# A change to a kernel

A Trainium2 kernel in raw Bass. Each change is traced through the code before it is run; then its result is given, and at the end why.

## The inputs

From the reference program:

~~~python
D_MODEL = 2048
BATCH = 1
SEQ = 1024
DEPTH = 1
DEC_BATCH = 8
DEC_SEQ = 1
PAST_LEN = 1024
PAGE_SIZE = 128
N_META = 16
POOL_WINDOWS = (2, 4, 8, 16)
N_POOL_GROUPS = len(POOL_WINDOWS)
POOL_W = D_MODEL // 2
POOL_GROUP = POOL_W // N_POOL_GROUPS
POOL_PAD = max(POOL_WINDOWS) - 1
ATTN_W = D_MODEL // 2
HEAD_DIM = 128
N_HEADS = ATTN_W // HEAD_DIM
N_KV_HEADS = 2
GQA_GROUP = N_HEADS // N_KV_HEADS
N_IDX_HEADS = 16
IDX_DIM = 64
TOPK_MAX = 256
Q_BLOCK = 128
D_MIX = POOL_W + ATTN_W
SPLIT_WIDTHS = (POOL_W, POOL_W, N_HEADS * HEAD_DIM, N_KV_HEADS * HEAD_DIM, N_KV_HEADS * HEAD_DIM,
                ATTN_W, N_IDX_HEADS * IDX_DIM, IDX_DIM, N_IDX_HEADS)
D_IN_PROJ = sum(SPLIT_WIDTHS)
RMS_EPS = 1e-6
kernel_name = 'hymba_pool_dsa_alibi_step'
_drawn_inputs = setup_inputs
def setup_inputs(seed: int = 0) -> dict:
    key = jax.random.key(seed)
    ks = jax.random.split(key, 14)
    n_pages = PAST_LEN // PAGE_SIZE
    n_used = DEC_BATCH * n_pages
    n_phys = n_used + max(1, n_used // 4)
    nrm = jax.random.normal
    page_table = jax.random.permutation(ks[0], n_phys)[:n_used].reshape(DEC_BATCH, n_pages).astype(jnp.int32)
    return {
        'x_prompt': nrm(ks[1], (BATCH, SEQ, D_MODEL), jnp.float32),
        'x_sample': nrm(ks[2], (DEC_BATCH, DEC_SEQ, D_MODEL), jnp.float32),
        'cache_k': nrm(ks[3], (DEPTH, n_phys, PAGE_SIZE, N_KV_HEADS, HEAD_DIM), jnp.float32),
        'cache_v': nrm(ks[4], (DEPTH, n_phys, PAGE_SIZE, N_KV_HEADS, HEAD_DIM), jnp.float32),
        'cache_idx_k': nrm(ks[5], (DEPTH, n_phys, PAGE_SIZE, IDX_DIM), jnp.float32),
        'state_pool': nrm(ks[6], (DEPTH, DEC_BATCH, POOL_PAD, POOL_W), jnp.float32),
        'page_table': page_table,
        'meta_tokens': nrm(ks[7], (N_META, D_MODEL), jnp.float32),
        'norm_g': 1.0 + 0.1 * nrm(ks[8], (DEPTH, D_MODEL), jnp.float32),
        'w_in': nrm(ks[9], (DEPTH, D_MODEL, D_IN_PROJ), jnp.float32) * D_MODEL ** -0.5,
        'w_pool': nrm(ks[10], (DEPTH, N_POOL_GROUPS, POOL_GROUP, POOL_GROUP), jnp.float32) * POOL_GROUP ** -0.5,
        'pool_scale': 1.0 + 0.1 * nrm(ks[11], (DEPTH, POOL_W), jnp.float32),
        'w_out': nrm(ks[12], (DEPTH, D_MIX, D_MODEL), jnp.float32) * D_MIX ** -0.5,
        'final_norm_g': 1.0 + 0.1 * nrm(ks[13], (D_MODEL,), jnp.float32),
    }
def setup_inputs(seed=0):
    import zlib
    import numpy as np
    out = dict(_drawn_inputs(seed))
    spreads = {}
    factors = {}
    for name, (base, spread) in spreads.items():
        noise = np.random.default_rng([zlib.crc32(name.encode()), seed]).standard_normal(out[name].shape)
        drawn = base * np.exp(spread * noise) if base else spread * noise
        out[name] = jnp.asarray(drawn.astype(out[name].dtype))
    for name, factor in factors.items():
        out[name] = (out[name] * factor).astype(out[name].dtype)
    return out
~~~

## The kernel

This version passes the check below. Parts that the changes do not touch are left out, as marked.

~~~python
from contextlib import ExitStack
import concourse.bass as bass
import numpy as np
from concourse import mybir
F32 = mybir.dt.float32
F32R = mybir.dt.float32r
I32 = mybir.dt.int32
ALU = mybir.AluOpType
ACT = mybir.ActivationFunctionType
AX = mybir.AxisListType
D = 2048
META, SEQ, NSAMP = 16, 1024, 8
L = META + SEQ
T = L + NSAMP
NTILE = -(-T // 128)
TAIL = L - 128 * (NTILE - 1)
POOLW, GROUP, PAD = 1024, 256, 15
HEADS, KVH, HD = 8, 2, 128
IH, ID = 16, 64
PAST, PAGE, NPAGES = 1024, 128, 8
# ... lines 21 to 26 left out
KT = D // 128
HALF = KT // 2
NMAIN = C_QI // 128
NQI = IH * ID // 128
NOUT = D // 128
# ... lines 32 to 36 left out
BANK = 512
# ... lines 38 to 41 left out
NPROB = 3
FIRST_TOPK = TOPK // 128
TOPK_TILES = list(range(FIRST_TOPK, NTILE))
ROUNDS = TOPK // 8
def rows_of(i):
    return 128 if i < NTILE - 1 else TAIL
def cols_of(i):
# ... lines 49 to 58 stand in the diff
    p = np.arange(128)
    c[:, K_ID:K_ID + 128] = np.eye(128)
    c[:, K_S:K_S + L] = np.arange(L)[None]
    for i in range(NTILE):
# ... lines 63 to 69 stand in the diff
    for g in range(4):
        w = 2 << g
# ... lines 72 to 75 left out
def build(nc, io):
    xp, xs_, ck, cv, cik = (io[n] for n in ("x_prompt", "x_sample", "cache_k", "cache_v", "cache_idx_k"))
    state, ptab, meta = io["state_pool"], io["page_table"], io["meta_tokens"]
    norm_g, w_in, w_pool, pscale = io["norm_g"], io["w_in"], io["w_pool"], io["pool_scale"]
    w_out, fin_g, consts = io["w_out"], io["final_norm_g"], io["consts"]
    proj = nc.dram_tensor("proj_scratch", (DIN, T), F32, kind="Internal").ap()
    mixt = nc.dram_tensor("mix_scratch", (D, T), F32, kind="Internal").ap()
# ... lines 83 to 90 left out
    with ExitStack() as top:
        def sem(name):
            return top.enter_context(nc.semaphore(name))
        def sb(name, shape, dt=F32, ctx=top):
            return ctx.enter_context(nc.sbuf_tensor(name, shape, dt))
        ps = top.enter_context(nc.psum_tensor("ps", [128, 8, BANK], F32))
        psf = ps[:, :, :].rearrange("p b c -> p (b c)")
        cst = sb("cst", [128, K_S])
        ident = cst[:, K_ID:K_ID + 128]
        pages = sb("pages", [1, NSAMP * NPAGES], I32)
        with ExitStack() as c1:
            wslot = sb("wslot", [128, 4, NPAGES, KVH * HD], F32, c1)
        wraw = sb("wraw", [128, 4, HALF, 128])
# ... lines 104 to 109 stand in the diff
            pts = sb("pts", [128, 2, BANK], F32, c1)
            with ExitStack() as c2:
                vslot = sb("vslot", [128, 3, NPAGES, KVH * HD], F32, c2)
            qin = sb("qin", [128, 2, HEADS, 128], F32, c1)
# ... lines 114 to 129 stand in the diff
        with ExitStack() as c1:
            late = sb("late", [128, 2 * KT, T], F32, c1)
        ahi = sb("ahi", [128, KT, T], F32R)
        alo = sb("alo", [128, KT, T], F32R)
        with ExitStack() as c1:
# ... lines 135 to 140 left out
        stage = sb("stage", [128, 2, T])
        with ExitStack() as c1:
            with ExitStack() as c2:
                fh6 = sb("fh6", [128, 6, D], F32, c2)
            with ExitStack() as c2:
                orow = sb("orow", [128, 4, T], F32, c2)
# ... lines 147 to 171 left out
        with ExitStack() as c1:
# ... lines 173 to 177 left out
            pt = sb("pt", [128, 2, T], F32, c1)
            with ExitStack() as c2:
                pz = sb("pz", [128, 2, T], F32, c2)
            ulast = sb("ulast", [128, POOLW // 128, PAD + NSAMP], F32, c1)
# ... lines 182 to 187 stand in the diff
            osb = sb("osb", [128, 2, 4, 128], F32, c1)
            knew = sb("knew", [128, KVH, NSAMP], F32, c1)
# ... lines 190 to 202 stand in the diff
        SOFF = {i: sum(keys_of(j) for j in TOPK_TILES if j < i) for i in TOPK_TILES}
        vin = wraw[:, 0:2, :, :].rearrange("p g k n -> p g (k n)")
        relua = wraw[:, 2:4, :, :].rearrange("p g k n -> p (g k n)")
        def score_of(i):
            return score[:, SOFF[i]:SOFF[i] + keys_of(i)]
        S = {}
        for name in ("cst_in", "g_in", "x_in0", "x_in1", "x_in2", "x_sq", "x_rms", "x_sqrt", "x_scaled", "x_scaled_rest",
# ... lines 210 to 213 left out
                     "kvtok_kept0", "kvtok_kept1", "kv_out", "kv_turned", "gated", "o_stored0", "o_stored1",
                     "pv_mm", "vnew_in", "sv_used", "so_copied", "so_turned", "ck_in0", "ck_in1", "cv_in0", "cv_in1", "cv0_in4",
                     "cv0_in5", "cv0_in6", "cv0_in7", "cv1_in4", "cv1_in5", "cv1_in6", "cv1_in7",
                     "sgated", "os_stored", "o_in0", "o_in1", "o_in2", "o_in3", "o_hi", "o_lo",
# ... lines 218 to 225 stand in the diff
                     "wcol_in", "ikn_in", "maxed", "taken", "outs"):
            S[name] = sem(name)
        block = top.enter_context(nc.Block())
        B_MAIN = 1 + NQI
        B_OUT = B_MAIN + NMAIN
        WIDTH0 = ID + IH
        def parity(n):
            return 1 - n % 2
        def uses(n):
            return (n + 1) // 2 if n % 2 else n // 2 + 1
# ... lines 236 to 251 left out
        def load_block(q, n, src, width=128, i=None, guard=True):
            for s in range(2):
                load_half(q, n, s, src, width, 0 if i is None else i, guard)
# ... lines 255 to 263 left out
        def split_lo(dve, n, s, width=128, i=None):
            p = pair(n)
            add = 0 if i is None else 4 * i
# ... lines 267 to 362 left out
        def load_index_keys(q, j, half):
# ... lines 364 to 370 left out
            for b in range(2):
                for k, page in enumerate(page_ids(q, 2 * j + b, first, NPAGES // 2)):
                    q.dma_start((iload0, iload1)[j % 2][:, first + k, b, :], cik[0, bass.ds(page, 1), :, :].rearrange("o s d -> (o s) d")
                                ).then_inc(S[f"ik{half}_in{j % 2}"], 16)
# ... lines 375 to 377 left out
        def final_rows(t):
            if t < 6:
# ... lines 380 to 390 stand in the diff
                q.dma_start(dst[:, first + k, :], src[0, bass.ds(page, 1), :, :, :].rearrange("o s d e -> (o s) (d e)")
# ... lines 392 to 403 stand in the diff
        def quarter(i, r):
            nb = i + 1
            return range(r * nb // 4, (r + 1) * nb // 4)
        def evacuate(act, n, width=128, i=None, func=None, first=False, stored=True, scale=1.0):
# ... lines 408 to 410 left out
            if not first and stored:
                act.wait_ge(S[f"stored{p}"], 16 * (uses(n) - 1) + 16 * add1)
            f = func or ACT.Copy
            b = 3 * pair(n)
            if 1 <= n <= NQI:
                nc.scalar.activation(stage[:, p, RANKED:T].rearrange("p (c t) -> p c t", c=2),
                                     ps[:, b:b + 2, 0:RANKED_CHUNKS[0][1]], f, scale=scale).then_inc(S["evac"], 1)
# ... lines 418 to 424 left out
            nc.scalar.activation(stage[0:width, p, 700:T], ps[0:width, b + 2, 0:T - 700],
                                 f, scale=scale).then_inc(S["evac"], 1)
        def store_block(act, n, dst, width=128, i=None):
# ... lines 428 to 431 left out
            act.dma_start(dst[:, t0:T], stage[0:width, p, t0:T]).then_inc(S[f"stored{p}"], 16)
        ATILES = [8, 7, 6, 5, 4, 3, 2, 1, 0]
        AUNITS = [(i, g) for i in ATILES for g in range(KVH)]
        NHEAD = 4 * len(AUNITS)
        LAG = 7
        def back_blocks(k):
            if k < LAG or k >= NHEAD + LAG:
                return []
            v, r = divmod(k - LAG, 4)
            return [(v, j) for j in quarter(AUNITS[v][0], r)]
        def qbuf(u):
# ... lines 443 to 452 stand in the diff
            return sum(i + 1 for i, _ in AUNITS[:u])
        def dist_of(i):
            if i in SOFF:
                return score_of(i)
            return dist01[:, 128 * (i * (i + 1) // 2):128 * (i * (i + 1) // 2) + keys_of(i)]
        def page_ids(q, b, first=0, count=NPAGES):
            at = b * NPAGES + first
# ... lines 460 to 463 left out
        def _(sp):
            sp.dma_start(cst[:, :], consts[:, 0:K_S]).then_inc(S["cst_in"], 16)
# ... lines 466 to 580 left out
            for n in (B_OUT - 2, B_OUT - 1):
                sp.wait_ge(S[f"stored{parity(n)}"], 16 * uses(n))
# ... lines 583 to 586 left out
            for kv, name in ((0, "k"), (1, "v")):
                cols = slice(kv * KVH * HD, (kv + 1) * KVH * HD)
                sp.dma_start(io[f"new_{name}_prompt"][0, 0, 0:full].rearrange("(t p) g d -> p t (g d)", p=128),
                             kvtok[:, 0:NTILE - 1, cols]).then_inc(S["kv_out"], 16)
                sp.dma_start(io[f"new_{name}_prompt"][0, 0, full:L].rearrange("t g d -> t (g d)"),
                             kvtok[0:TAIL, NTILE - 1, cols]).then_inc(S["kv_out"], 16)
                sp.dma_start(io[f"new_{name}_sample"][0, :, 0].rearrange("b g d -> b (g d)"),
# ... lines 594 to 601 stand in the diff
                r = rows_of(i)
                sp.dma_start(mixt[POOLW + 512 * g:POOLW + 512 * g + 512, 128 * i:128 * i + r]
                             .rearrange("(h p) t -> p h t", p=128),
                             osb[:, u % 2, :, 0:r]).then_inc(S[f"o_stored{u % 2}"], 16)
                if g == 0 and u // KVH + 3 < NTILE:
# ... lines 607 to 628 stand in the diff
            for k in range(4, KT):
                if k == POOLW // 128:
                    with nc.allow_non_contiguous_dma(reason="32-byte rows"):
                        sp.wait_ge(S["sgated"], 1)
                        sp.dma_start(mixt[POOLW:D, L:T].rearrange("(h p) t -> p h t", p=128), osamp[:, :, :]
                                     ).then_inc(S["os_stored"], 16)
                    sp.wait_ge(S["os_stored"], 16)
# ... lines 636 to 642 stand in the diff
            for t in range(3):
                load_early_x(t)
            def load_late_x(u):
                c = slice(128 * (u % NOUT), 128 * (u % NOUT) + 128)
# ... lines 647 to 651 left out
                sp.dma_start(x[0:TAIL, 2, :], xp[0, SEQ - TAIL:SEQ, c]).then_inc(arrived, 16)
                sp.dma_start(x[TAIL:TAIL + NSAMP, 2, :], xs_[:, 0, c]).then_inc(arrived, 16)
# ... lines 654 to 675 left out
        def _(act):
# ... lines 677 to 683 left out
            for i in range(NTILE):
# ... lines 685 to 688 left out
                nc.scalar.activation(xsq[0:n, :], xt[0:n, i % 3, :], ACT.Square,
                                     accum_out=nst[0:n, 0, i:i + 1]).then_inc(S["x_sq"], 1)
# ... lines 691 to 848 left out
            for k in range(NHEAD + LAG):
# ... lines 850 to 861 left out
                if 1 <= k <= NHEAD:
# ... lines 863 to 867 left out
                    nc.scalar.activation(x, x, ACT.Exp, bias=ast[0:n, 0, u % NPROB, r:r + 1], scale=slope(h),
                                         accum_out=ast[0:n, 1, u % NPROB, r:r + 1]).then_inc(S["aexp"], 1)
                if k % 2 and 3 <= k < NHEAD + 2:
                    u, r = divmod(k - 2, 4)
                    n, w = rows_of(AUNITS[u][0]), keys_of(AUNITS[u][0])
# ... lines 873 to 910 stand in the diff
                act.wait_ge(S["w_used"], 2 * n + 2)
                if u < NOUT:
                    to, banks_ = stage[:, p, META:768].rearrange("p (c t) -> p c t", c=2), ps[:, b:b + 2, 0:376]
                else:
                    to, banks_ = stage[:, p, 0:T - 768], ps[:, b, 0:T - 768]
                nc.scalar.activation(to, banks_, ACT.Copy).then_inc(S["evac"], 1)
            square_count = [0]
            def squares(c, q, tiles):
                for t in tiles:
# ... lines 920 to 924 left out
                    nc.scalar.activation(ps[0:n, 2, :], final_rows(t)[0:n, q, :], ACT.Square,
                                         accum_out=fst[0:n, q, t:t + 1]).then_inc(S["squared"], 1)
# ... lines 927 to 969 left out
        def _(dve):
            tick = [0]
            def chain(ins):
                tick[0] += 1
                ins.then_inc(S["small"], 1)
                dve.wait_ge(S["small"], tick[0])
# ... lines 976 to 1149 left out
            def normalize(u, r):
# ... lines 1151 to 1153 left out
                inverse = nc.vector.reciprocal(ast[0:n, 2, u % NPROB, r:r + 1], ast[0:n, 1, u % NPROB, r:r + 1])
# ... lines 1155 to 1159 left out
                nc.vector.tensor_scalar(x, x, ast[0:n, 2, u % NPROB, r:r + 1], None, ALU.mult).then_inc(S["normed0"], 1)
# ... lines 1161 to 1173 left out
            for k in range(NHEAD):
# ... lines 1175 to 1178 left out
                if u >= NPROB and r == 0:
                    dve.wait_ge(S["p_turned"], blocks_to(u - NPROB + 1))
# ... lines 1181 to 1183 left out
                nc.vector.tensor_tensor_reduce(x, dist_of(i)[0:n, :], psf[0:n, o:o + w], 1.0, NEG_TAKEN, ALU.add,
                                               ALU.max, peak).then_inc(S["abias"], 1)
                dve.wait_ge(S["abias"], k + 1)
                nc.vector.tensor_scalar(peak, peak, -slope(4 * g + r), None, ALU.mult).then_inc(S["amax"], 1)
                if k >= 2:
                    normalize(*divmod(k - 2, 4))
                if g == KVH - 1 and r == 2 and u // KVH + 1 < NTILE:
# ... lines 1191 to 1237 stand in the diff
                dve.wait_ge(S["h_turned"], u + 1)
                if c == 0:
# ... lines 1240 to 1246 left out
                a, at = n // 4, slice(128 * (n % 4), 128 * (n % 4) + 128)
# ... lines 1248 to 1272 left out
            def scale(t, first, last):
# ... lines 1274 to 1306 left out
        def _(pe):
# ... lines 1308 to 1482 left out
            def scores(k):
# ... lines 1484 to 1491 left out
                pieces = banks(w) if o % BANK == 0 else [(BANK * b + w % BANK, BANK) for b in range(w // BANK)]
# ... lines 1493 to 1515 left out
            for k in range(NHEAD + LAG):
# ... lines 1517 to 1521 left out
                for v, j in back_blocks(k):
# ... lines 1523 to 1525 left out
                    if j == 0:
                        pe.wait_ge(S["normed0"], 2 * v + 2)
                        pe.wait_ge(S["normed1"], 2 * v + 2)
# ... lines 1529 to 1533 left out
                    last.then_inc(S["p_turned"], 1)
# ... lines 1535 to 1537 left out
                    t += 1
            if waiting:
# ... lines 1540 to 1604 stand in the diff
                if u == 0:
                    pe.wait_ge(S["sgated"], 1)
# ... lines 1607 to 1615 left out
            for u in range(UNITS):
                n = B_OUT + u
                pe.wait_ge(S["evac"], before(n) + 1)
                for s in range(2):
# ... lines 1620 to 1635 stand in the diff
        def _(pool):
            tick = [0]
            def chain(ins):
                tick[0] += 1
                ins.then_inc(S["pool_step"], 1)
                pool.wait_ge(S["pool_step"], tick[0])
            for i in range(NTILE):
# ... lines 1643 to 1649 left out
                nc.gpsimd.tensor_tensor(x, x, gb[0:n, DSPLIT:D], ALU.mult).then_inc(S["x_scaled_rest"], 1)
# ... lines 1651 to 1673 left out
            for g in range(POOLW // GROUP):
# ... lines 1675 to 1693 left out
                nc.gpsimd.tensor_tensor(pz[:, :, :], pz[:, :, :], pt[:, :, :], ALU.mult).then_inc(S["p_gated"], 1)
# ... lines 1695 to 1697 left out
            for t in range(FIRST_TOPK):
                pool.wait_ge(S["dist_made"], FIRST_TOPK)
                nc.gpsimd.affine_select(out=dist_of(t), in_=dist_of(t), compare_op=ALU.is_ge, fill=NEG_BIAS,
                                        base=128 * t, pattern=[[-1, keys_of(t)]], channel_multiplier=1
                                        ).then_inc(S["dist_masked"], 1)
            pool.wait_ge(S["kv_turned"], NTILE)
            pool.wait_ge(S["pages_in"], 16)
# ... lines 1705 to 1711 stand in the diff
                pool.wait_ge(S["squared"], 24 + 3 * (q + 1))
                for t in LATE_TILES:
                    n = cols_of(t)
                    x = final_rows(t)[0:n, q, :]
                    nc.gpsimd.tensor_tensor(x, x, fg[0:n, q, :], ALU.mult).then_inc(S["hg_made"], 1)
# ... lines 1717 to 1723 left out
def kernel(**inputs):
# ... lines 1725 to 1729 left out
    io = {n: nc.dram_tensor(n, a.shape, mybir.dt.from_np(a.dtype), kind="ExternalInput").ap()
          for n, a in arrays.items()}
    for n, shape in _OUTS:
        io[n] = nc.dram_tensor(n, shape, F32, kind="ExternalOutput").ap()
# ... lines 1734 to 1736 left out
~~~

## The check

Each version is built for the chip and then run in the instruction-level simulator with its race detector on. The run must end, and the outputs must be finite and agree with the reference within bounds. A version can fail by a data race, a semaphore race, a deadlock, NaN or inf, wrong values, a read of memory that it has not written, or a refusal by the build. The simulator fills memory that was never written with NaN and refuses most reads of bytes that still belong to an earlier tile.

## Change 1, to the kernel above

~~~diff
--- before.py
+++ after.py
@@ -49,10 +49,12 @@
     return 128 if i < NTILE - 1 else T - 128 * i
 def keys_of(i):
     return min(128 * (i + 1), L)
+def sample_row(b):
+    return 32 * (b % 4) + 8 * (b // 4)
 def banks(width):
     return [(c, min(BANK, width - c)) for c in range(0, width, BANK)]
 K_ID, K_TQ, K_ESEL, K_ONEB, K_SLOPE, K_TOKEN, K_CINV, K_STATE, K_S = np.cumsum(
-    [0, 128, NTILE, 64, 8, 1, TAIL, 4 * 16, 4 * 8]).tolist()
+    [0, 128, NTILE, 128, 8, 1, TAIL, 4 * 16, 4 * 8]).tolist()
 K_ALL = K_S + L
 def constants():
     c = np.zeros((128, K_ALL), np.float32)
@@ -63,7 +65,7 @@
         c[:, K_TQ + i] = -(128 * i + p)
     c[32:40, K_TQ + NTILE - 1] = -PAST
     for b in range(NSAMP):
-        c[32 + b, K_ESEL + 8 * b:K_ESEL + 8 * b + 8] = 1
+        c[32 + b, K_ESEL + sample_row(b):K_ESEL + sample_row(b) + 8] = 1
         c[16 * b:16 * b + 16, K_ONEB + b] = 1
     c[:, K_SLOPE] = 2.0 ** -(p % 8 + 1)
     c[p, K_TOKEN + p % TAIL] = 1
@@ -104,6 +106,8 @@
         whi = sb("whi", [128, 2, HALF, 128], F32R)
         wlo = sb("wlo", [128, 2, HALF, 128], F32R)
         with ExitStack() as c1:
+            with ExitStack() as c2:
+                skt1 = sb("skt1", [128, 4, PAST], F32, c2)
             akh = sb("akh", [128, KVH, L], F32R, c1)
             akl = sb("akl", [128, KVH, L], F32R, c1)
             kvtok = sb("kvtok", [128, NTILE, 2 * KVH * HD], F32, c1)
@@ -114,16 +118,15 @@
             qh = sb("qh", [128, 2, HEADS, 128], F32R, c1)
             ql = sb("ql", [128, 2, HEADS, 128], F32R, c1)
             slot = sb("slot", [128, 2, NPAGES, KVH * HD], F32, c1)
+            vnew0 = sb("vnew0", [1, NSAMP // 2 * KVH * HD], F32, c1)
             with ExitStack() as c2:
                 prob = sb("prob", [128, NPROB, 4, L], F32, c2)
             with ExitStack() as c2:
-                slot67 = sb("slot67", [128, 2, NPAGES, KVH * HD], F32, c2)
+                vslot67 = sb("vslot67", [128, 2, NPAGES, KVH * HD], F32, c2)
                 vslot3 = sb("vslot3", [128, NPAGES, KVH * HD], F32, c2)
-                skt = sb("skt", [128, 2, PAST], F32, c2)
-                qz = sb("qz", [128, NSAMP * KVH, 64], F32, c2)
-                sbias = sb("sbias", [64, PAST + 1], F32, c2)
-                sprob = sb("sprob", [64, PAST + 1], F32, c2)
-                spt = sb("spt", [128, NPAGES + 1, 64], F32, c2)
+                skt0 = sb("skt0", [128, 4, PAST], F32, c2)
+                sprob = sb("sprob", [128, PAST + 1], F32, c2)
+                spt = sb("spt", [128, NPAGES + 1, 128], F32, c2)
         with ExitStack() as c1:
             oparts = sb("oparts", [128, KT, 2, T], F32R, c1)
             ohi, olo = oparts[:, :, 0, :], oparts[:, :, 1, :]
@@ -182,6 +185,8 @@
             ulrow = sb("ulrow", [PAD + NSAMP, POOLW], F32, c1)
             strow = sb("strow", [NSAMP * PAD, POOLW], F32, c1)
         with ExitStack() as c1:
+            with ExitStack() as c2:
+                vnew1 = sb("vnew1", [1, NSAMP // 2 * KVH * HD], F32, c2)
             spos = sb("spos", [128, L], F32, c1)
             dist01 = sb("dist01", [128, 3 * 128], F32, c1)
             zin = sb("zin", [128, 2, HEADS, 128], F32, c1)
@@ -190,13 +195,11 @@
             qsamp = sb("qsamp", [128, HEADS, NSAMP], F32, c1)
             zsamp = sb("zsamp", [128, HEADS, NSAMP], F32, c1)
             ast = sb("ast", [128, 3, NPROB, 4], F32, c1)
-            sst64 = sb("sst64", [64, 3], F32, c1)
+            sfold = sb("sfold", [128, 3], F32, c1)
             osamp = sb("osamp", [128, HEADS, NSAMP], F32, c1)
             vtail = sb("vtail", [128, KVH, T - 128 * (NTILE - 1)], F32, c1)
-            with ExitStack() as c2:
-                kin = sb("kin", [128, KVH, T], F32, c2)
-            with ExitStack() as c2:
-                vnew = sb("vnew", [1, NSAMP * KVH * HD], F32, c2)
+            kin = sb("kin", [128, KVH, T], F32, c1)
+            qz = sb("qz", [128, NSAMP * KVH, 32], F32, c1)
         dead = late[:, :, 0:BANK]
         fg = dead[:, 12:16, :]
         xblk = dead[:, 16:18, 0:384].rearrange("p b (t d) -> p b t d", d=128)
@@ -218,8 +221,8 @@
                      "xb_in0", "xb_in1", "h_added", "h_turned", "squared", "fx_in",
                      "fg_in", "hg_made", "f_scale", "f_act", "f_rms", "f_sqrt", "f_done", "y_out0", "y_out1",
                      "ak_hi", "ak_lo", "knew_kept", "aqk", "aq_hi", "aq_lo", "p_turned", "pt_copied", "amax", "aexp",
-                     "abias", "normed0", "normed1", "inverse", "dist_made", "dist_masked", "sk_turned", "sk_copied", "sqk", "smax", "sexp",
-                     "sp_turned", "spt_copied", "qz_made", "sdist", "sbias_made", "snormed",
+                     "abias", "normed0", "normed1", "inverse", "dist_made", "dist_masked", "sk_turned", "sk_copied0", "sk_copied1", "sqk", "smax", "sexp",
+                     "sp_turned", "spt_copied0", "spt_copied1", "qz_made", "sinverse",
                      "kiw_turned", "kiw_kept", "kiraw_in", "ki_hi", "ki_lo", "q_in", "q_hi", "q_lo",
                      "logits", "relu_done", "scored", "score_init", "wlast_in", "last_summed", "last_scored",
                      "ik0_in0", "ik0_in1", "ik1_in0", "ik1_in1", "ik_turned", "ik_copied", "qb_ready", "slogits", "srelu", "ssum", "ssum_kept",
@@ -380,11 +383,22 @@
                 return fh6[:, t, :].rearrange("p (s c) -> p s c", c=BANK)
             return dead[:, 4 * (t - 6):4 * (t - 6) + 4, :]
         def key_slot(b):
-            return wslot[:, b, :, :] if b < 4 else late_slot(b)
-        def late_slot(b):
-            return slot[:, b - 4, :, :] if b < 6 else slot67[:, b - 6, :, :]
+            if b < 4:
+                return wslot[:, b, :, :]
+            if b < 6:
+                return slot[:, b - 4, :, :]
+            home = (stage, kin)[b - 6][:, :, :].rearrange("p a t -> p (a t)")
+            return home[:, 0:NPAGES * KVH * HD].rearrange("p (k c) -> p k c", k=NPAGES)
         def value_slot(b):
-            return vslot[:, b, :, :] if b < 3 else vslot3[:, :, :] if b == 3 else late_slot(b)
+            if b < 4:
+                return vslot[:, b, :, :] if b < 3 else vslot3[:, :, :]
+            return slot[:, b - 4, :, :] if b < 6 else vslot67[:, b - 6, :, :]
+        def sample_turn(m):
+            r, j = divmod(m, 4)
+            half, g = divmod(r, KVH)
+            return j + 4 * half, g
+        def turned_keys(m):
+            return (skt0, skt1)[m // 4 % 2][:, m % 4, :]
         def load_pages(q, src, dst, b, half, arrived):
             first = half * NPAGES // 2
             for k, page in enumerate(page_ids(q, b, first, NPAGES // 2)):
@@ -392,12 +406,15 @@
                             ).then_inc(S[arrived], 16)
         def load_keys(q, b, half):
             if b == 6:
-                q.wait_ge(S["p_turned"], blocks_to(len(AUNITS)))
-                q.wait_ge(S[f"ck_in{half}"], 8 * 6 * NPAGES)
+                for n in (B_OUT - 2, B_OUT - 1):
+                    q.wait_ge(S[f"stored{parity(n)}"], 16 * uses(n))
+            if b == 7:
+                q.wait_ge(S["ak_lo"], 1)
+                q.wait_ge(S["knew_kept"], 1)
             load_pages(q, ck, key_slot(b), b, half, f"ck_in{half}")
         def load_values(q, b, half):
-            if b >= 4:
-                q.wait_ge(S["sk_turned"], KVH * (b + 1))
+            if b in (4, 5):
+                q.wait_ge(S["sk_turned"], 4 * 3 + b - 4 + 1)
             load_pages(q, cv, value_slot(b), b, half, f"cv_in{half}" if b < 4 else f"cv{half}_in{b}")
         def slope(h):
             return 2.0 ** -(h + 1)
@@ -443,10 +460,11 @@
             return (u // KVH) % 2
         def score_bank(k, w):
             return 0 if k % 2 == 0 else 1536 - (w - 2 * BANK if w > 2 * BANK else 0)
-        SAMPLE_BANKS = (0, 1, 2, 5)
-        sout = skt[0:HEADS, :, :].rearrange("p a (j c) -> p (a j) c", c=BANK)
+        sout = skt0[:, 0:2, 0:KVH * HD]
+        OPERAND_ORDER = [2, 3, 0, 1] + list(range(4, KT))
         def sample_out(b):
-            return ps[0:HEADS, SAMPLE_BANKS[b // 2], 256 * (b % 2):256 * (b % 2) + 256]
+            at = 32 * (b % 4)
+            return ps[at:at + 32, b // 4, 0:KVH * HD]
         def out_bank(u):
             return 7 if u % 2 == 0 else 2
         def blocks_to(u):
@@ -594,8 +612,10 @@
                              kvtok[TAIL:TAIL + NSAMP, NTILE - 1, cols]).then_inc(S["kv_out"], 16)
             sp.wait_ge(S["ak_lo"], 1)
             sp.wait_ge(S["knew_kept"], 1)
-            sp.dma_start(vnew[0:1, :].rearrange("o (b c) -> o b c", b=NSAMP),
-                         kvtok[TAIL:TAIL + NSAMP, NTILE - 1, KVH * HD:2 * KVH * HD]).then_inc(S["vnew_in"], 16)
+            for half, new in enumerate((vnew0, vnew1)):
+                r = TAIL + NSAMP // 2 * half
+                sp.dma_start(new[0:1, :].rearrange("o (b c) -> o b c", b=NSAMP // 2),
+                             kvtok[r:r + NSAMP // 2, NTILE - 1, KVH * HD:2 * KVH * HD]).then_inc(S["vnew_in"], 16)
             load_q(2)
             for u, (i, g) in enumerate(AUNITS):
                 sp.wait_ge(S["gated"], u + 1)
@@ -607,22 +627,22 @@
                     load_q(u // KVH + 3)
                 if g == KVH - 1 and u // KVH + 2 < NTILE:
                     load_z(u // KVH + 2)
-                if 2 <= u < 8:
+                if 2 <= u < 2 + NSAMP:
                     load_keys(sp, u - 2, 0)
                 if u == len(AUNITS) - 2:
                     sp.wait_ge(S["p_turned"], blocks_to(len(AUNITS)))
-                    for b in (6, 7):
-                        load_keys(sp, b, 0)
-                    for b in range(4):
+                    for b in (0, 1, 2, 3, 6, 7):
                         load_values(sp, b, 0)
-            for k in range(4):
-                sp.dma_start(orow[:, k, :], mixt[128 * k:128 * k + 128, :]).then_inc(S[f"o_in{k}"], 16)
+            def load_operand(n):
+                k = OPERAND_ORDER[n]
+                sp.dma_start(orow[:, n % 4, :], mixt[128 * k:128 * k + 128, :]).then_inc(S[f"o_in{n % 4}"], 16)
+            for n in range(4):
+                load_operand(n)
+            sp.wait_ge(S["sk_turned"], 8)
+            load_block(sp, B_OUT, w_out[0, :, 0:128])
             load_values(sp, 4, 0)
             load_values(sp, 5, 0)
-            load_block(sp, B_OUT, w_out[0, :, 0:128])
             load_block(sp, B_OUT + 1, w_out[0, :, 128:256])
-            load_values(sp, 6, 0)
-            load_values(sp, 7, 0)
             def load_early_x(t):
                 for r0, n, src in x_parts(t):
                     sp.dma_start(fh6[r0:r0 + n, t, :], src).then_inc(S["fx_in"], 16)
@@ -636,7 +656,7 @@
                     for p in range(2):
                         sp.wait_ge(S[f"o_stored{p}"], 16 * len(AUNITS[p::2]))
                 sp.wait_ge(S["o_lo"], k - 3)
-                sp.dma_start(orow[:, k % 4, :], mixt[128 * k:128 * k + 128, :]).then_inc(S[f"o_in{k % 4}"], 16)
+                load_operand(k)
                 if k in (11, 13, 15):
                     load_early_x(3 + (k - 11) // 2)
             sp.wait_ge(S["o_lo"], KT)
@@ -873,38 +893,41 @@
                     act.wait_ge(S["inverse"], (k - 1) // 2)
                     x = prob[0:n, u % NPROB, r, 0:w]
                     nc.scalar.activation(x, x, ACT.Copy, scale=ast[0:n, 2, u % NPROB, r:r + 1]).then_inc(S["normed1"], 1)
-            def operand_hi(k):
-                act.wait_ge(S[f"o_in{k % 4}"], 16 * (k // 4 + 1))
-                nc.scalar.activation(ohi[:, k, :], orow[:, k % 4, :], ACT.Copy).then_inc(S["o_hi"], 1)
-            for m in range(NSAMP * KVH):
-                b, g = divmod(m, KVH)
+            def operand_hi(n):
+                act.wait_ge(S[f"o_in{n % 4}"], 16 * (n // 4 + 1))
+                nc.scalar.activation(ohi[:, OPERAND_ORDER[n], :], orow[:, n % 4, :], ACT.Copy).then_inc(S["o_hi"], 1)
+            for m in range(0, NSAMP * KVH, 2):
                 act.wait_ge(S["sk_turned"], m + 1)
-                if m == 0:
-                    act.wait_ge(S["p_turned"], blocks_to(len(AUNITS)))
-                if m >= 2:
-                    act.wait_ge(S["sqk"], m - 1)
-                nc.scalar.activation(skt[:, m % 2, :], psf[:, 2048 + 1024 * (m % 2):3072 + 1024 * (m % 2)],
-                                     ACT.Copy).then_inc(S["sk_copied"], 1)
-                if m == 8:
+                if m >= 8:
+                    act.wait_ge(S["sqk"], m // 4 - 1)
+                nc.scalar.activation(turned_keys(m), psf[:, 2048:3072], ACT.Copy).then_inc(S["sk_copied0"], 1)
+                if m == 10:
                     act.wait_ge(S["kv_out"], 16 * 6)
-                    act.wait_ge(S["vnew_in"], 16)
-                if m in (8, 10, 12, 14):
-                    operand_hi((m - 8) // 2)
+                    act.wait_ge(S["vnew_in"], 16 * 2)
+                if m in (10, 12):
+                    operand_hi((m - 10) // 2)
             act.wait_ge(S["smax"], 1)
-            nc.scalar.activation(sprob[:, :], sprob[:, :], ACT.Exp, bias=sst64[:, 0:1],
-                                 scale=cst[0:64, K_SLOPE:K_SLOPE + 1],
-                                 accum_out=sst64[:, 1:2]).then_inc(S["sexp"], 1)
+            nc.scalar.activation(sprob[:, :], psf[:, 0:PAST + 1], ACT.Exp, bias=sfold[:, 0:1],
+                                 scale=cst[:, K_SLOPE:K_SLOPE + 1],
+                                 accum_out=sfold[:, 1:2]).then_inc(S["sexp"], 1)
             for s in range(2):
                 split_hi(act, B_OUT, s)
             act.wait_ge(S["sp_turned"], 1)
-            nc.scalar.activation(spt[:, 0:NPAGES, :], ps[:, 3, :].rearrange("p (j r) -> p j r", r=64), ACT.Copy)
-            nc.scalar.activation(spt[0:1, NPAGES, :], ps[0:1, 4, 0:64], ACT.Copy).then_inc(S["spt_copied"], 1)
-            for j in range(NSAMP // 2):
-                act.wait_ge(S["sv_used"], 2 * j + 2)
-                nc.scalar.activation(sout[:, j, :], ps[0:HEADS, SAMPLE_BANKS[j], :], ACT.Copy).then_inc(S["so_copied"], 1)
-            act.wait_ge(S["so_turned"], NSAMP // 2)
-            for k in range(4, KT):
-                operand_hi(k)
+            nc.scalar.activation(spt[:, 0:4, :], ps[:, 3, :].rearrange("p (j r) -> p j r", r=128), ACT.Copy)
+            nc.scalar.activation(spt[0:1, NPAGES, :], ps[0:1, 5, 0:128], ACT.Copy).then_inc(S["spt_copied0"], 1)
+            for n in (2, 3):
+                operand_hi(n)
+            act.wait_ge(S["sinverse"], 1)
+            for half in range(2):
+                act.wait_ge(S["sv_used"], half + 1)
+                nc.scalar.activation(sout[:, half, :], ps[:, half, 0:KVH * HD], ACT.Copy, scale=sfold[:, 2:3]
+                                     ).then_inc(S["so_copied"], 1)
+                if half == 0:
+                    for n in (4, 5, 6):
+                        operand_hi(n)
+            act.wait_ge(S["so_turned"], 1)
+            for n in range(7, KT):
+                operand_hi(n)
             def out_evacuate(u):
                 n = B_OUT + u
                 p, b = parity(n), 3 * pair(n)
@@ -1191,47 +1214,58 @@
                     query_rest(u // KVH + 1)
                 if r == 0 and u >= 3:
                     gate(u - 3)
+                if k == 32:
+                    chain(nc.vector.memset(qz[:, :, :], 0.0))
+                    for m in range(NSAMP * KVH):
+                        b, kv = sample_turn(m)
+                        at = 8 * (b // 4) + 4 * kv
+                        x = nc.vector.tensor_copy(qz[:, m, at:at + 4], qsamp[:, 4 * kv:4 * kv + 4, b])
+                    x.then_inc(S["qz_made"], 1)
             normalize(len(AUNITS) - 1, 2)
             normalize(len(AUNITS) - 1, 3)
             gate(len(AUNITS) - 3)
             gate(len(AUNITS) - 2)
-            dve.wait_ge(S["p_turned"], blocks_to(len(AUNITS)))
-            chain(nc.vector.memset(qz[:, :, :], 0.0))
-            for m in range(NSAMP * KVH):
-                b, g = divmod(m, KVH)
-                x = nc.vector.tensor_copy(qz[:, m, 8 * b + 4 * g:8 * b + 4 * g + 4], qsamp[:, 4 * g:4 * g + 4, b])
-            x.then_inc(S["qz_made"], 1)
             gate(len(AUNITS) - 1)
-            dve.wait_ge(S["sdist"], 1)
-            nc.vector.tensor_copy(sbias[:, :], psf[0:64, 0:PAST + 1]).then_inc(S["sbias_made"], 1)
-            def operand_lo(k):
-                dve.wait_ge(S["o_hi"], k + 1)
-                nc.vector.tensor_tensor(olo[:, k, :], orow[:, k % 4, :], ohi[:, k, :].bitcast(F32),
+            def operand_lo(n):
+                k = OPERAND_ORDER[n]
+                dve.wait_ge(S["o_hi"], n + 1)
+                nc.vector.tensor_tensor(olo[:, k, :], orow[:, n % 4, :], ohi[:, k, :].bitcast(F32),
                                         ALU.subtract).then_inc(S["o_lo"], 1)
-            for k in range(4):
-                operand_lo(k)
-            dve.wait_ge(S["sqk"], NSAMP * KVH)
-            dve.wait_ge(S["sbias_made"], 1)
-            chain(nc.vector.tensor_tensor(sprob[:, :], psf[0:64, 0:PAST + 1], sbias[:, :], ALU.add))
-            chain(nc.vector.tensor_reduce(sst64[:, 0:1], sprob[:, :], AX.X, ALU.max))
-            nc.vector.scalar_tensor_tensor(out=sst64[:, 0:1], in0=sst64[:, 0:1], scalar=-1.0,
-                                           in1=cst[0:64, K_SLOPE:K_SLOPE + 1], op0=ALU.mult, op1=ALU.mult
+            for m in range(1, NSAMP * KVH, 2):
+                dve.wait_ge(S["sk_turned"], m + 1)
+                if m >= 8:
+                    dve.wait_ge(S["sqk"], m // 4 - 1)
+                nc.vector.tensor_copy(turned_keys(m), psf[:, 3072:4096]).then_inc(S["sk_copied1"], 1)
+                if m == 13:
+                    operand_lo(0)
+            operand_lo(1)
+            dve.wait_ge(S["sqk"], 4)
+            chain(nc.vector.tensor_reduce(sfold[:, 0:1], psf[:, 0:PAST + 1], AX.X, ALU.max))
+            nc.vector.scalar_tensor_tensor(out=sfold[:, 0:1], in0=sfold[:, 0:1], scalar=-1.0,
+                                           in1=cst[:, K_SLOPE:K_SLOPE + 1], op0=ALU.mult, op1=ALU.mult
                                            ).then_inc(S["smax"], 1)
             dve.wait_ge(S["sexp"], 1)
-            chain(nc.vector.reciprocal(sst64[:, 2:3], sst64[:, 1:2]))
-            nc.vector.tensor_scalar(sprob[:, :], sprob[:, :], sst64[:, 2:3], None, ALU.mult).then_inc(S["snormed"], 1)
+            nc.vector.reciprocal(sfold[:, 2:3], sfold[:, 1:2]).then_inc(S["sinverse"], 1)
+            dve.wait_ge(S["sp_turned"], 1)
+            nc.vector.tensor_copy(spt[:, 4:NPAGES, :], ps[:, 4, :].rearrange("p (j r) -> p j r", r=128)
+                                  ).then_inc(S["spt_copied1"], 1)
             for s in range(2):
                 split_lo(dve, B_OUT, s)
-            dve.wait_ge(S["so_turned"], NSAMP // 2)
-            for g in range(KVH):
-                heads = slice(4 * g, 4 * g + 4)
-                turned = ps[:, 6, 0:KVH * HEADS * NSAMP].rearrange("p (b x) -> p b x", b=NSAMP)
-                last = nc.vector.tensor_tensor(osamp[:, heads, :].rearrange("p h b -> p b h"),
-                                               turned[:, :, HEADS * g + 4 * g:HEADS * g + 4 * g + 4],
-                                               zsamp[:, heads, :].rearrange("p h b -> p b h"), ALU.mult)
+            for n in range(2, 7):
+                operand_lo(n)
+            dve.wait_ge(S["so_turned"], 1)
+            for half in range(2):
+                for g in range(KVH):
+                    heads, mates = slice(4 * g, 4 * g + 4), slice(4 * half, 4 * half + 4)
+                    at = 128 * (KVH * half + g)
+                    turned = ps[:, 6, at:at + 128].rearrange("p (j x) -> p j x", x=32)
+                    x0 = 8 * half + 4 * g
+                    last = nc.vector.tensor_tensor(osamp[:, heads, mates].rearrange("p h b -> p b h"),
+                                                   turned[:, :, x0:x0 + 4],
+                                                   zsamp[:, heads, mates].rearrange("p h b -> p b h"), ALU.mult)
             last.then_inc(S["sgated"], 1)
-            for k in range(4, KT):
-                operand_lo(k)
+            for n in range(7, KT):
+                operand_lo(n)
             chain(nc.vector.memset(fst[:, :, :], 0.0))
             def add_residual(u):
                 c, n = divmod(u, NOUT)
@@ -1540,65 +1574,75 @@
                 weighted(*waiting)
             pe.wait_ge(S["abias"], NHEAD)
             pe.wait_ge(S["pt_copied"], blocks_to(len(AUNITS)))
-            for m in range(NSAMP * KVH + 1):
-                if m < NSAMP * KVH:
-                    b, g = divmod(m, KVH)
-                    if g == 0 and b in (0, 6):
-                        for half in range(2):
-                            pe.wait_ge(S[f"ck_in{half}"], 8 * NPAGES * (6 if b == 0 else NSAMP))
-                    if m == 1:
-                        pe.wait_ge(S["gated"], len(AUNITS))
-                        for c, w in banks(PAST + 1):
-                            last = nc.tensor.matmul(psf[0:64, c:c + w], cst[32:40, K_ESEL:K_ESEL + 64],
-                                                    score_of(NTILE - 1)[32:40, c:c + w], start=True, stop=True)
-                        last.then_inc(S["sdist"], 1)
-                    if m >= 2:
-                        pe.wait_ge(S["sk_copied"], m - 1)
-                    for k in range(NPAGES):
-                        o = 2048 + 1024 * (m % 2) + 128 * k
-                        last = nc.tensor.transpose(psf[:, o:o + 128], key_slot(b)[:, k, 128 * g:128 * g + 128], ident)
-                    last.then_inc(S["sk_turned"], 1)
-                if m == 1:
-                    pe.wait_ge(S["qz_made"], 1)
-                    pe.wait_ge(S["sbias_made"], 1)
-                    pe.wait_ge(S["knew_kept"], 1)
-                if m:
-                    b, g = divmod(m - 1, KVH)
-                    pe.wait_ge(S["sk_copied"], m)
-                    q = qz[:, m - 1, :]
-                    for c, w in banks(PAST):
-                        nc.tensor.matmul(psf[0:64, c:c + w], q, skt[:, (m - 1) % 2, c:c + w], start=m == 1,
-                                         stop=m == NSAMP * KVH)
-                    nc.tensor.matmul(psf[0:64, PAST:PAST + 1], q, knew[:, g, b:b + 1], start=m == 1,
-                                     stop=m == NSAMP * KVH).then_inc(S["sqk"], 1)
-            pe.wait_ge(S["snormed"], 1)
+            def turn_keys(m):
+                b, g = sample_turn(m)
+                if m == 0:
+                    for half in range(2):
+                        pe.wait_ge(S[f"ck_in{half}"], 8 * NPAGES * NSAMP)
+                if m >= 2:
+                    pe.wait_ge(S[f"sk_copied{m % 2}"], m // 2)
+                for k in range(NPAGES):
+                    o = 2048 + 1024 * (m % 2) + 128 * k
+                    last = nc.tensor.transpose(psf[:, o:o + 128], key_slot(b)[:, k, 128 * g:128 * g + 128], ident)
+                last.then_inc(S["sk_turned"], 1)
+            def sample_scores(r):
+                pe.wait_ge(S["sk_copied0"], 2 * r + 2)
+                pe.wait_ge(S["sk_copied1"], 2 * r + 2)
+                pieces = [(j, c, BANK) for c in range(0, PAST, BANK) for j in range(4)] + [(j, PAST, 1) for j in range(4)]
+                for j, c, w in pieces:
+                    b, g = sample_turn(4 * r + j)
+                    keys = turned_keys(4 * r + j)[:, c:c + w] if c < PAST else knew[:, g, b:b + 1]
+                    last = nc.tensor.matmul(psf[32 * j:32 * j + 32, c:c + w], qz[:, 4 * r + j, :], keys,
+                                            start=False, stop=r == 3)
+                last.then_inc(S["sqk"], 1)
+            turn_keys(0)
+            pe.wait_ge(S["gated"], len(AUNITS) - 1)
+            turn_keys(1)
+            pe.wait_ge(S["gated"], len(AUNITS))
+            for c, w in banks(PAST + 1):
+                nc.tensor.matmul(psf[:, c:c + w], cst[32:40, K_ESEL:K_ESEL + 128],
+                                 score_of(NTILE - 1)[32:40, c:c + w], start=True, stop=False)
+            turn_keys(2)
+            turn_keys(3)
+            pe.wait_ge(S["qz_made"], 1)
+            pe.wait_ge(S["knew_kept"], 1)
+            for r in range(4):
+                if r < 3:
+                    turn_keys(4 * r + 4)
+                    turn_keys(4 * r + 5)
+                sample_scores(r)
+                if r < 3:
+                    turn_keys(4 * r + 6)
+                    turn_keys(4 * r + 7)
+            pe.wait_ge(S["sexp"], 1)
             for k in range(NPAGES):
-                nc.tensor.transpose(ps[:, 3, 64 * k:64 * k + 64], sprob[:, 128 * k:128 * k + 128], ident[0:64, 0:64])
-            nc.tensor.transpose(ps[0:1, 4, 0:64], sprob[:, PAST:PAST + 1], ident[0:64, 0:64]).then_inc(S["sp_turned"], 1)
-            pe.wait_ge(S["spt_copied"], 1)
-            pe.wait_ge(S["vnew_in"], 16)
-            def turn_samples(j):
-                pe.wait_ge(S["so_copied"], j + 1)
-                for x in range(2 * KVH):
-                    o = HEADS * (2 * KVH * j + x)
-                    last = nc.tensor.transpose(ps[:, 6, o:o + HEADS], sout[:, j, 128 * x:128 * x + 128],
-                                               ident[0:HEADS, 0:HEADS])
-                last.then_inc(S["so_turned"], 1)
-            for b in range(NSAMP):
-                for half in range(2):
-                    if b == 0:
-                        pe.wait_ge(S[f"cv_in{half}"], 16 * 4 * NPAGES // 2)
-                    if b >= 4:
-                        pe.wait_ge(S[f"cv{half}_in{b}"], 16 * NPAGES // 2)
-                o = HEADS * b
+                nc.tensor.transpose(psf[:, 1536 + 128 * k:1536 + 128 * k + 128], sprob[:, 128 * k:128 * k + 128], ident)
+            nc.tensor.transpose(ps[0:1, 5, 0:128], sprob[:, PAST:PAST + 1], ident).then_inc(S["sp_turned"], 1)
+            pe.wait_ge(S["spt_copied0"], 1)
+            pe.wait_ge(S["spt_copied1"], 1)
+            pe.wait_ge(S["vnew_in"], 32)
+            for half in range(2):
+                for part in range(2):
+                    if half == 0:
+                        pe.wait_ge(S[f"cv_in{part}"], 16 * 4 * NPAGES // 2)
+                        continue
+                    for b in range(4, NSAMP):
+                        pe.wait_ge(S[f"cv{part}_in{b}"], 16 * NPAGES // 2)
                 for k in range(NPAGES):
-                    nc.tensor.matmul(sample_out(b), spt[:, k, o:o + HEADS],
-                                     value_slot(b)[:, k, :], start=k == 0, stop=False)
-                nc.tensor.matmul(sample_out(b), spt[0:1, NPAGES, o:o + HEADS], vnew[0:1, 256 * b:256 * b + 256],
-                                 start=False, stop=True).then_inc(S["sv_used"], 1)
-                if b >= 2 and b % 2 == 0:
-                    turn_samples(b // 2 - 1)
-            turn_samples(NSAMP // 2 - 1)
+                    for j in range(4):
+                        b = j + 4 * half
+                        nc.tensor.matmul(sample_out(b), spt[:, k, 32 * j:32 * j + 32], value_slot(b)[:, k, :],
+                                         start=k == 0, stop=False)
+                for j in range(4):
+                    last = nc.tensor.matmul(sample_out(j + 4 * half), spt[0:1, NPAGES, 32 * j:32 * j + 32],
+                                            (vnew0, vnew1)[half][0:1, 256 * j:256 * j + 256], start=False, stop=True)
+                last.then_inc(S["sv_used"], 1)
+            pe.wait_ge(S["so_copied"], 2)
+            for half in range(2):
+                for g in range(KVH):
+                    at = 128 * (KVH * half + g)
+                    last = nc.tensor.transpose(ps[:, 6, at:at + 128], sout[:, half, 128 * g:128 * g + 128], ident)
+            last.then_inc(S["so_turned"], 1)
             def turn_h(u):
                 n = B_OUT + u
                 pe.wait_ge(S["evac"], n + 1)
@@ -1620,16 +1664,16 @@
                     pe.wait_ge(S["w_lo"], 2 * n + s + 1)
                     if s and u:
                         turn_h(u - 1)
-                    for k in range(HALF):
-                        a = s * HALF + k
+                    for n0, a in enumerate(OPERAND_ORDER[s * HALF:(s + 1) * HALF]):
+                        k = a % HALF
                         if u == 0:
-                            pe.wait_ge(S["o_lo"], a + 1)
+                            pe.wait_ge(S["o_lo"], s * HALF + n0 + 1)
                         for w, x in ((whi, 0), (whi, 1), (wlo, 0)):
                             for c, (t0, tn) in enumerate(OUT_CHUNKS[u // NOUT]):
                                 last = nc.tensor.matmul(ps[:, 3 * pair(n) + c, 0:tn], w[:, s, k, :],
                                                         oparts[:, a, x, t0:t0 + tn],
-                                                        start=a == 0 and w is whi and x == 0,
-                                                        stop=a == KT - 1 and w is wlo)
+                                                        start=a == OPERAND_ORDER[0] and w is whi and x == 0,
+                                                        stop=a == OPERAND_ORDER[-1] and w is wlo)
                     last.then_inc(S["w_used"], 1)
             turn_h(UNITS - 1)
         @block.gpsimd
@@ -1705,7 +1749,7 @@
             for b in range(NSAMP):
                 load_keys(pool, b, 1)
             pool.wait_ge(S["p_turned"], blocks_to(len(AUNITS)))
-            for b in range(NSAMP):
+            for b in (0, 1, 2, 3, 6, 7, 4, 5):
                 load_values(pool, b, 1)
             pool.wait_ge(S["fg_in"], 16)
             for q in range(3):
~~~

### Trace

1. Hunks in diff order.
- Constants: `sample_row`, ESEL widened from 64 to 128 columns.
- SBUF: `skt1`, `vnew0`, `vslot67`, `skt0`, `sprob`, `spt` resized or moved; `vnew1`, `sfold`, `qz` in the late scope, `kin` no longer nested.
- Semaphores: `sk_copied0/1`, `spt_copied0/1`, `sinverse` come in; `sdist`, `sbias_made`, `snormed` go.
- Helpers: keys 6 and 7 live in `stage` and `kin`; `sample_turn`, `turned_keys`, new guards in `load_keys`/`load_values`.
- `sout`, `sample_out` in banks 0 and 1, `OPERAND_ORDER`.
- SP: two `vnew` loads, reordered keys, values, weights and operands.
- ACT and DVE split the key copies; softmax reads PSUM directly; normalization moves to `sout`.
- PE: four score rounds over four column quadrants, two value halves, reordered final contraction. Pool: value order.

2. Indices. `sample_row(b)` gives 0, 32, 64, 96, 8, 40, 72, 104, eight rows each. The ESEL matmul puts each sample's distance there. `qz` column `8*(b//4)+4*kv` plus head is the same row inside quadrant b%4. Slope row p has exponent p%8+1, which is the head. Rows 16 to 31 of a quadrant get zero scores, exp(0)=1 and sum 1025, so they stay finite. Indexing agrees.

3. PSUM accumulation. Does `start=False` add to the distances? ESEL issues `start=True` with M=128 on columns 0:512, 512:1024 and 1024:1025, setting the bits in all four quadrants. Each later [32, w] matmul at partition 32j adds. The Trainium skill's PSUM page makes the bits per quadrant and column, and nothing issues another start there until the value matmuls. Output starts at 0/32/64/96 are legal column tiles. The value matmuls start once per quadrant per bank, with k==0 for each j, so no start clears a neighbour quadrant. This closes.

4. Turn loop. `turn_keys` alternates banks 4-5 and 6-7. At m=2 it waits `sk_copied0`≥1; m=9 needs `sk_copied1`≥4; m=15 needs 7. Round r waits for 2r+2 on each, 8 at the end. Copy m=8 waits `sqk`≥1, m=12 waits 2, protecting the alternation of `skt0`/`skt1`. Can this cycle? In round 1 PE issues turns 8, 9 (copies 6, 7 need no `sqk`), scores(1), then turn 10, needing copy 8, which needs scores(0), already issued. Round 2: turn 14 needs copy 12, needing scores(1). No cycle. ACT at m=10 also waits on `kv_out`, `vnew_in` and an operand load; SP issues these without waiting on later turns.

5. First use of banks. Bank 7 holds unit 16's output, covered by `gated`≥17; bank 2 holds unit 17's, covered by 18 before ESEL. `abias` and `pt_copied` cover the rest at the loop head. Closed.

6. Memory below `prob`, in bytes from the scope base: `akh` 0-8320, `akl` to 16640, `kvtok` to 35072, `pts` to 39168, `qin/qh/ql` (also `vslot`) to 63744, `slot` to 80128, `vnew0` to 84224, `prob` 49920 more to 134144. `oparts` is 16*2*1048*4 = 134144, so this scope does not exceed it. The tail holds 16384+8192+16384+4100+4608 = 49668 bytes, within `prob`.

7. Is `skt0` written by ACT while `prob` is being read, now that the `p_turned` wait is gone? The first copy waits `sk_turned`≥1. PE increments that after waiting `pt_copied` for every block, and those copies follow the P transposes. Ordered. `skt1` (0-16384) overlays `akh/akl`, whose last readers are the score matmuls before `abias` NHEAD. Ordered too.

8. Operands over live buffers. Each `oparts` k is 8384 bytes. k=2,3 span 16768-33536, all `kvtok`; ACT waits six `kv_out` and `vnew_in` 32 first. k=0,1 overlay `skt1` and are written after `sp_turned`, hence after round 3. k=4,5,6 end at 58688, over `vslot` 0-2, written after `sv_used`≥1. k=7 onward reaches `slot` and waits `so_turned` through n≥7. DVE follows `o_hi` each time. The order list is exactly what the overlap needs.

9. Key homes. `wslot` is 32768 bytes, equal to `wraw+whi+wlo`. Samples 0-3 are turned by m=0..7, and SP waits `sk_turned`≥8 before loading B_OUT weights. `slot` 0 is last read at m=12, the wait is 13; `slot` 1 at m=14, the wait is 15 by arithmetic 12+5-4+1 = 14. That disagrees: correct in the next step.

10. Correction: m=12+j, half 1, j = b-4. Sample 4 has j=0, m=12, count 13; sample 5 has j=1, m=13, count 14. Both waits match.

11. `stage` and `kin` hold 2096 floats and 2048 are used. `stage` waits for both last stores; later evacuations of `stage` follow `w_used` of B_OUT, after all turns on PE. `kin` waits `ak_lo` and `knew_kept`, plus `kv_turned` on Pool. SP's `kvtok` stores also precede. PE waits `ck_in` 8*8*8 = 512, the full four pages times 16 times eight samples, so no partial count is trusted.

12. Values. `cv_in` 256 is four samples times 64; the others are 64 each on their own semaphores. `vslot67` is loaded after every `p_turned`.

13. Softmax. DVE reduces banks 0-2, ACT exponentiates after `smax`, PE waits `sexp` before transposing into banks 3, 4, 5. ACT reads 3 and 5, DVE reads 4. Value outputs go to banks 0 and 1 only after `sexp`, and ACT copies bank 0 while PE writes bank 1. The inverse is applied per row in `sout`, over `skt0`, whose last reader is round 2. Four 128-column transposes fill bank 6; `x0 = 8*half+4*g` picks the right rows. No collision.

14. Does SP block? At operand 8 it waits `sgated`. DVE first does `operand_lo` 2..6, whose loads SP issued at 4..6 behind `o_lo` 1..3; values 4 and 5 were issued earlier. PE half 1 then proceeds, so `sgated` arrives.

15. Final contraction: starts at a=2, stops at a=15, waits count positions, and `k = a % HALF` matches the weight half. Fine.

16. `vnew1` overlays the first 4096 bytes of `spos`, written after `ak_lo` and `knew_kept`. Are all reads of `spos` earlier? Those lines are left out. `qsamp` being ready at k=32 also rests on left-out lines. The late scope grows by about 2 KiB for `qz`, and the space total cannot be formed.

17. Forecast: the printed code shows no failing access. The riskiest new one is `skt1`/`oparts` over `akh/akl` and `kvtok`, closed by `abias` NHEAD and by `kv_out` with `vnew_in`. The remaining risk is a race on `spos`. A pass is expected.

Verdict before the run: it passes the check (chance of passing: 77 in 100).

### Result

The version passed the check. It also gave the right result on a Trainium2 chip.

## Why change 1 passed

A near version failed with a data race:

~~~text
PsumBankConflict: PSUM bank conflict (core 0): PE WRITE(ps) and the earlier DVE READ(ps) both use PSUM bank 7, partitions 0-31, and nothing orders them: the earlier instruction is DVE instruction #1169 and engine PE is only synchronized with DVE instructions through #1168.
Prior Instruction I-5447 : DVE TensorTensor wait:S[o_stored0]>=128 out=[dt.float32@osb_set:[[1024, 128], [1, 512]]] in=[dt.float32@ps_set+3584:[[4096, 128], [1, 512]], dt.float32@zin_set:[[2048, 128], [1, 512]]] op=AluOpType.mult  update:S[gated]++1
[cut]
~~~

From that version to this one:

~~~diff
--- before.py
+++ after.py
@@ -1597,4 +1597,5 @@
                 last.then_inc(S["sqk"], 1)
             turn_keys(0)
+            pe.wait_ge(S["gated"], len(AUNITS) - 1)
             turn_keys(1)
             pe.wait_ge(S["gated"], len(AUNITS))
~~~

The place most easily broken is `turn_keys(1)`. It writes `psf` from column 3072 to 4096, banks 6 and 7. By `out_bank(u)`, bank 7 holds the output of even units, the last being unit 16 of 18. DVE reads it in the gate multiplication, and that instruction raises `gated` to 17. `pe.wait_ge(S["gated"], len(AUNITS) - 1)` waits for 17, so the transpose cannot begin first.

The near version lacks only this line. Its message names a PE write against a DVE TensorTensor reading `ps_set+3584`. 3584/512 is bank 7, and its wait `o_stored0>=128` is eight stores of even units, so it is unit 16's gate. The later wait for 18 came after `turn_keys(1)` and did not help. `turn_keys(0)` writes banks 4 and 5, so it can precede both waits. In the earlier kernel, the wait for all 18 at `m == 1` stood before that trip's transposes.

The rule is from the PSUM page of the Trainium skill and the message: two engines on one bank and quadrant need an order.

The trace in hindsight. The forecast was right; step 5 decided it, with both waits and banks correct.

Step 9, "`slot` 1 at m=14, the wait is 15", is false: sample 5 is last read at m=13 and waits for 14, as step 10 corrects. Step 14, "operand_lo 2..6, whose loads SP issued at 4..6", is false: operands 2 and 3 come from the opening `range(4)`; only 4, 5 and 6 come from the loop.

Step 16 rested on left-out lines for `spos`, `qsamp` and the space total. The run shows no race on `spos` or `qsamp` and a build that fits.

To carry over. When a change moves PE writes ahead of a wait, map each write to its PSUM banks and check that the last reader of every bank on another engine is waited for before that write, not a later one.
